# A change to a kernel

A Trainium2 kernel in raw Bass. Each change is traced through the code before it is run; then its result is given, and at the end why.

## The inputs

From the reference program:

~~~python
D_MODEL = 1024
BATCH = 1
SEQ = 512
DEPTH = 2
N_A_LAYERS = DEPTH // 2
N_B_LAYERS = DEPTH - N_A_LAYERS
SSM_EXPAND = 2
D_INNER = SSM_EXPAND * D_MODEL
SSM_HEAD_DIM = 64
SSM_HEADS = D_INNER // SSM_HEAD_DIM
SSM_GROUPS = 4
SSM_STATE = 128
CONV_WIDTH = 4
CHUNK = 256
CONV_DIM = D_INNER + 2 * SSM_GROUPS * SSM_STATE
SSM_IN_DIM = D_INNER + CONV_DIM + SSM_HEADS
MLA_HEADS = 16
QK_NOPE = 64
QK_ROPE = 32
V_HEAD = 64
Q_LORA = 384
KV_LORA = 256
ROPE_BASE = 10000.0
Q_BLOCK = 128
MLA_IN_DIM = Q_LORA + MLA_HEADS * V_HEAD
EPS = 1e-6
DEPTH_2 = 1
GRID_W = 64
CTX_LEN = 256
HEAD_DIM = 128
N_Q_HEADS = 8
N_KV_HEADS = 2
Q_PER_KV = N_Q_HEADS // N_KV_HEADS
ROPE_THETA = 10000.0
GLA_HEADS = 4
GLA_DK = D_MODEL // (2 * GLA_HEADS)
GLA_DV = D_MODEL // GLA_HEADS
GLA_GATE_RANK = 16
GLA_GATE_NORM = 16.0
GLA_CHUNK = 64
D_FF = 4 * D_MODEL
N_CTX_GROUPS = 6
D_IN = int(sum(IN_SIZES))
IN_OFFSETS = tuple(int(o) for o in np.cumsum(IN_SIZES)[:-1])
_drawn_inputs = setup_inputs
def setup_inputs(seed=0):
    out = dict(first_inputs(seed))
    for name, value in second_inputs(seed + 1).items():
        if name != "x":
            out[name + "_2"] = value
    return out
def setup_inputs(seed=0):
    import zlib
    import numpy as np
    out = dict(_drawn_inputs(seed))
    spreads = {}
    factors = {'g_pre': 4.94,
     'ssm_conv_b': 5.26,
     'ssm_g_out': 7.669,
     'kv_g_in': 8.0,
     'kv_g_latent': 8.0,
     'mla_g_q': 8.0,
     'g_final': 5.455,
     'ctx_2': 3.895,
     'c_ctx_2': 3.172,
     'norm1_2': 8.0,
     'q_norm_2': 8.0,
     'k_norm_2': 8.0,
     'w_gk_fwd_2': 5.293,
     'b_gk_fwd_2': 27.152,
     'w_gk_bwd_2': 4.656,
     'b_gk_bwd_2': 24.318,
     'gla_norm_2': 26.761,
     'norm2_2': 17.282,
     'ssm_D': 3.173}
    for name, (base, spread) in spreads.items():
        noise = np.random.default_rng([zlib.crc32(name.encode()), seed]).standard_normal(out[name].shape)
        drawn = base * np.exp(spread * noise) if base else spread * noise
        out[name] = jnp.asarray(drawn.astype(out[name].dtype))
    for name, factor in factors.items():
        out[name] = (out[name] * factor).astype(out[name].dtype)
    return out
~~~

## The kernel

This version passes the check below. Parts that the changes do not touch are left out, as marked.

~~~python
import numpy as np
import concourse.bass as bass
from concourse import mybir
from concourse.alu_op_type import AluOpType as ALU
from contextlib import ExitStack, contextmanager
F32 = mybir.dt.float32
F32R = mybir.dt.float32r
BF16 = mybir.dt.bfloat16
I32 = mybir.dt.int32
U8 = mybir.dt.uint8
ACT = mybir.ActivationFunctionType
AX = mybir.AxisListType
P = 128
T = 512
TT = T // P
D = 1024
# ... lines 17 to 34 left out
QLC, KVC = QL // P, KVL // P
QUAD = 4
CTX = 256
# ... lines 38 to 47 left out
GLH, DK, DV = 4, 128, 256
# ... lines 49 to 74 left out
ADA_STEPS = 4
# ... lines 76 to 153 left out
NORM_AT = _norm_table()
@contextmanager
def trips(eng, n):
    if n == 1:
        yield 0
    else:
        with eng.Fori(0, n) as i:
            yield i
class Steps:
    def __init__(self, eng, sem):
        self.eng, self.sem, self.n, self.base = eng, sem, 0, 0
# ... lines 165 to 167 left out
    def wait(self):
        self.eng.wait_ge(self.sem, self.base + self.n)
# ... lines 170 to 175 left out
def _build(nc, ins, out):
    KB = 1024
    ctx = ExitStack()
    with ctx:
        base = -(-nc.sbuf_base // 32) * 32
        SLAB = 222 * KB
        ctx.enter_context(nc.sbuf_tensor("slab", [P, SLAB // 4], F32))
# ... lines 183 to 196 left out
        def sem(name):
            if name not in sems:
                sems[name] = ctx.enter_context(nc.semaphore(name))
            return sems[name]
# ... lines 201 to 248 left out
        def bank(n, parts=slice(0, P), cols=slice(0, T)):
            return ps[parts, n, cols]
        ARENA, ARENA_END = 155 * KB, 208 * KB
        rows_at = fixed.at
        after = Region(ARENA_END, SLAB)
# ... lines 254 to 276 left out
        def count_ahead(eng, who):
            for name in COUNTED_AHEAD[who]:
                eng.sem_inc(sem(name), AHEAD)
# ... lines 280 to 287 left out
        def here(eng):
            eng.sem_inc(sem("waits_ended"), 1)
# ... lines 290 to 500 left out
        def split_high(act, stage, i, n, size=None):
# ... lines 502 to 504 left out
            if stage in HEAD_STAGES:
                for source, hi, _ in by_head(stage, s):
                    ins_ = nc.scalar.activation(hi, source, ACT.Copy)
                ins_.then_inc(hi_ready, 1)
                return
            nc.scalar.activation(flat(wh, s, size), flat(raw, s, size), ACT.Copy).then_inc(hi_ready, 1)
# ... lines 511 to 531 left out
        def accumulate(dst, w_hi, w_lo, x_hi, x_lo, before=None, ks=None, low=None):
# ... lines 533 to 542 left out
        def project(dst, stage, n, x_hi, x_lo, k, m, cols=None, before=None, ks=None, low=None):
            s, cols = slot(stage, n), cols or slice(0, m)
            vh, vl = flat(wh, s, k * m, k), flat(wl, s, k * m, k)
            return accumulate(dst, [vh[:, j, cols] for j in range(k)], [vl[:, j, cols] for j in range(k)],
                              [x_hi(j) for j in range(k)], [x_lo(j) for j in range(k)], before, ks,
                              None if low is None else lambda j: low(j, m))
        def done(eng, k, count=None, of=None):
            if of is not None:
                eng.wait_ge(of, count)
            eng.sem_inc(stage_done, 1)
            eng.wait_ge(stage_done, 3 * k)
# ... lines 554 to 615 left out
        def norm_high(act, name, dst, shift=None, n=T, at_=0, count=None):
            written = NORM_AT[name][2] + at_
            for j in range(count or NORM_AT[name][4]):
                act.wait_ge(norm_v_ready, written + j + 1)
                if shift is None:
                    ins = nc.scalar.activation(dst(j), normed_at_(name, written + j, n), ACT.Copy)
# ... lines 622 to 648 left out
        def norm_chunk(eng, name, at_=0):
            return lambda k: eng.wait_ge(norm_lo, NORM_AT[name][2] + at_ + k + 1)
        def norm_written(eng, name):
            eng.wait_ge(norm_lo, NORM_AT[name][2] + NORM_AT[name][4])
# ... lines 653 to 665 left out
        def load_rows(eng, sources):
            for name, col in sources:
                v = as_rows(ins[name])
                eng.dma_start(vrows[col % P:col % P + v.shape[0], col // P, :], v).then_inc(rows_in, 16)
# ... lines 670 to 676 left out
        def pe_start(pe):
# ... lines 678 to 692 left out
            for t, rows in enumerate((127, 128, 10)):
                ins_ = nc.tensor.transpose(bank(7)[:, t * P:t * P + rows], vrows[0:rows, t, :], ident[0:rows, 0:rows])
# ... lines 695 to 851 left out
        def act_start(act):
# ... lines 853 to 855 left out
            for c in range(DC):
                act.wait_ge(sem("x_turned"), c + 1)
                nc.scalar.activation(resid[:, c], bank(3 + c % 2), ACT.Copy).then_inc(sem("x_copied"), 1)
# ... lines 859 to 865 left out
        def act_mamba(act):
# ... lines 867 to 874 left out
            def take_conv(stage, i, g, n):
# ... lines 876 to 880 left out
                nc.scalar.activation(conv_in[:, n, PAD:PAD + T], bank(n % 2), ACT.Copy).then_inc(acc_free[n % 2], 1)
                split_ahead(act, stage, i, n)
            def take_ctx(c):
                act.wait_ge(sem("ctx_turned"), c // 2 + 1)
                nc.scalar.activation(ctx_f[:, c:c + 2].rearrange("p c t -> p (c t)"), bank(CTX_BANKS[c // 2]), ACT.Copy).then_inc(sem("ctx_copied"), 1)
# ... lines 886 to 962 left out
            def high(g, p):
                act.wait_ge(sem("gv_ready"), g * 4 + p + 1)
                nc.scalar.activation(bh[:, normed_at(g) + p], bank(2 + p % 2), ACT.Copy).then_inc(sem("ghi_ready"), 1)
# ... lines 966 to 977 left out
            for g in range(GROUPS - 1):
# ... lines 979 to 988 left out
                nc.scalar.activation(zs[:, 0], bank(0), ACT.Copy).then_inc(acc_free[0], 1)
# ... lines 990 to 1075 left out
        def dve_mamba(dve):
# ... lines 1077 to 1153 left out
            def modulate(m):
# ... lines 1155 to 1160 left out
                for k in range(2):
                    if k:
                        st.wait()
                    for a in range(2):
# ... lines 1165 to 1167 left out
                        else:
                            last = pair == ADA_STEPS - 1 and k == 1
                            ins_ = nc.vector.scalar_tensor_tensor(mod_part[:, block % 2, a] if last else o, w, scale, o, ALU.mult, ALU.add)
# ... lines 1171 to 1204 left out
            def heads(g):
                def take(pair):
                    take_y(pair)
                    take_gate(pair)
# ... lines 1209 to 1216 left out
                for h in range(GH):
# ... lines 1218 to 1225 left out
                    if h % 2 and h >= 3:
                        take((h - 3) // 2)
# ... lines 1228 to 1233 left out
                take(3)
# ... lines 1235 to 1337 left out
        def pe_mla(pe):
# ... lines 1339 to 1377 left out
            def project_q(u, piece, ks=range(QLC)):
                s, m = slot("mla_q", u), QLC * QUAD * NOPE
                part, cols = (slice(m, m + QLC * P), slice(0, P)) if piece == 0 else (slice(0, m), slice((piece - 1) * P, piece * P))
# ... lines 1381 to 1386 left out
                ins_ = accumulate(bank(b), [vh[:, k, cols] for k in range(QLC)], [vl[:, k, cols] for k in range(QLC)],
# ... lines 1388 to 1497 left out
        def act_mla(act):
# ... lines 1499 to 1530 left out
            def take_k(u):
                for pr in range(2):
                    act.wait_ge(sem("k_projected"), 2 * u + pr + 1)
                    nc.scalar.activation(keys[0][0:NOPE, 2 * u + pr], bank(pr, slice(0, NOPE)), ACT.Copy).then_inc(sem("k_taken"), 1)
                    nc.scalar.activation(keys[1][0:NOPE, 2 * u + pr], bank(pr, slice(NOPE, P)), ACT.Copy).then_inc(sem("k_taken"), 1)
                    act.wait_ge(sem("k_taken"), 4 * u + 2 * pr + 2)
                    act.sem_inc(acc_free[pr], 1)
            def take_q(u, piece):
                act.wait_ge(*((sem("q_projected"), 2 * u + piece + 1) if piece < 2 else (unit_done, unit("mla_q", 0, u) + 1 + CREDIT)))
                if piece == 0:
                    if u:
                        act.wait_ge(sem("q_roped"), QUAD * u)
                    nc.scalar.activation(q_rot[:], bank(0), ACT.Copy, scale=MLA_SCALE).then_inc(acc_free[0], 1)
# ... lines 1544 to 1547 left out
                nc.scalar.activation(query(h, slice(0, NOPE)), bank(b, slice(0, NOPE)), ACT.Copy, scale=MLA_SCALE).then_inc(sem("q_taken"), 1)
                nc.scalar.activation(query(h + 1, slice(0, NOPE)), bank(b, slice(NOPE, P)), ACT.Copy, scale=MLA_SCALE).then_inc(sem("q_taken"), 1)
# ... lines 1550 to 1560 left out
            def copy_turned(h, part):
# ... lines 1562 to 1565 left out
                for t in TURNS[part]:
                    ins_ = nc.scalar.activation(probs_t[h % 2][:, 0:t + 1, t * P:(t + 1) * P],
                                                bank(6 + part % 2)[:, n * P:n * P + SEEN[t]].rearrange("p (k n) -> p k n", n=P), ACT.Copy)
                    n += t + 1
                ins_.then_inc(sem("probs_copied"), 1)
            def gate_high(pair):
                act.wait_ge(sem("o_taken"), pair + 1)
                nc.scalar.activation(ah[:, pair], norm_v[:, 0], ACT.Copy).then_inc(sem("o_high"), 1)
# ... lines 1574 to 1615 left out
        def dve_mla(dve):
# ... lines 1617 to 1627 left out
            def sum_ctx():
                first, acc = NORM_AT["ctx"][1], norm_v[:, 2, 0:CTX]
                for j in range(first, first + DC):
                    dve.wait_ge(norm_sq_ready, j + 1)
                    if j > first:
                        dve.wait_ge(norm_sq_used, j)
                        nc.vector.tensor_tensor(acc, acc, norm_sq[:, j % 2, 0:CTX], ALU.add).then_inc(norm_sq_used, 1)
                    else:
                        nc.vector.tensor_copy(acc, norm_sq[:, j % 2, 0:CTX]).then_inc(norm_sq_used, 1)
# ... lines 1637 to 1841 left out
        before, before_c, total, total_e = [], [], [], []
# ... lines 1843 to 1849 left out
        MID = ("P1", "P5", "P6", "P3", "P7", "P2", "P4")
        MID_BANKS = ((2, 3), (4, 5), (2, 3), (4, 5), (2, 3), (6, 7), (2, 3))
        MID_BEGINS = (0, 1, 5)
        MID_FORMER = (-1, -4, 0, 1, 2, -2, 4)
        MID_QUARTER = ((0, 0), (1, 1), (0, 1), (0, 1), (1, 1), (0, 0), (1, 0))
        MID_SOURCE = (0, 0, 0, 3, 1, 2, 0)
        MID_UNITS = 2 * len(MID)
# ... lines 1857 to 1859 left out
        acc = at("acc", [P, TT, D], F32, 0)
# ... lines 1861 to 1869 left out
        COUNTS_ON = {"mid_high": ("exp_done", MH * TT), "mid_low": ("probs_ready", MH * TT),
                     "mid_done": ("probs_turned", 3 * MH), "quarters_summed": ("o_taken", MH // 2), "sums_ready": ("q_taken", MH),
                     "sums_high": ("probs_copied", 3 * MH), "sums_low": ("k_taken", MH)}
        def again(name, i=0, per=0, n=0):
            former, base_ = COUNTS_ON[name]
            return sem(former), i * per + (base_ + n)
        def counts(name):
            return sem(COUNTS_ON[name][0])
        def mid_unit(r, u):
            return 2 * r + u + 1
# ... lines 1880 to 1886 left out
        def mid_left(r, k, t):
            tok, late = slice(t * P, (t + 1) * P), slice(HALF + t * P, HALF + (t + 1) * P)
            return {"P1": (bh[:, k, tok], bl[:, k, tok]), "P2": (bh[:, DC // 2 + k, tok], bl[:, DC // 2 + k, tok]),
                    "P3": (sum_hi[:, S4, k, tok], sum_lo[:, S4, k, tok]), "P4": (bh[:, DC // 2 + k, late], bl[:, DC // 2 + k, late]),
                    "P5": (sum_hi[:, S1, k, tok], sum_lo[:, S1, k, tok]), "P6": (sum_hi[:, S2, k, tok], sum_lo[:, S2, k, tok]),
                    "P7": (bh[:, k, late], bl[:, k, late])}[MID[r]]
# ... lines 1893 to 1900 left out
        def pe_gqa(pe):
# ... lines 1902 to 1953 left out
            def scores(n):
# ... lines 1955 to 1966 left out
                for cols, dst in ((slice(0, T), bank(b)), (slice(T, TA), bank(b + 1)[:, 0:CTX])):
                    for k, (q, keys_) in enumerate(terms):
                        ins_ = nc.tensor.matmul(dst, q[:, j % 2, tile], keys_[:, j // QPK, cols], start=k == 0, stop=k == 2)
# ... lines 1970 to 2026 left out
        def act_gqa(act):
# ... lines 2028 to 2057 left out
            def high_k(n):
                act.wait_ge(sem("qk_ready"), k_at(n))
                nc.scalar.activation(k_hi[:, n], k_feat[:, n], ACT.Copy).then_inc(sem("qk_high"), 1)
            def high_q(j):
# ... lines 2062 to 2064 left out
                nc.scalar.activation(q_hi[:, j % 2], p_cos[:], ACT.Copy).then_inc(sem("qk_high"), 1)
# ... lines 2066 to 2072 left out
            def copy_turned(n):
# ... lines 2074 to 2076 left out
                nc.scalar.activation(g_probs_t[:, n % 2].rearrange("p k n -> p (k n)"), ps[:, 6:8].rearrange("p b n -> p (b n)")[:, 0:TA],
                                     ACT.Copy).then_inc(sem("g_copied"), 1)
            def high(j):
                act.wait_ge(sem("g_o"), TT * (j + 1))
                nc.scalar.activation(bh[:, j], bank(1), ACT.Copy).then_inc(sem("g_high"), 1)
            def stack_high(j):
                if j == 0:
                    nc.scalar.activation(wg_hi[:], wgk[:], ACT.Copy).then_inc(sem("decay_high"), 1)
                elif j == 1:
                    nc.scalar.activation(lr_s[QUARTER[1]], lr_s[QUARTER[0]].bitcast(F32), ACT.Copy).then_inc(sem("decay_high"), 1)
                elif j == 2:
                    for b in range(2):
                        act.wait_ge(acc_free[b], ACC0["lr"][b] + 2)
                    nc.scalar.activation(lr_s[QUARTER[3]], lr_s[QUARTER[2]].bitcast(F32), ACT.Copy).then_inc(sem("decay_high"), 1)
                elif j == 3:
                    nc.scalar.activation(wgs[QUARTER[2]], wg_hi[:].bitcast(F32), ACT.Copy).then_inc(sem("decay_high"), 1)
                elif j == 6:
                    act.wait_ge(sem("decay_low"), 2)
                    nc.scalar.activation(wgs[QUARTER[0]], wg_hi[:].bitcast(F32), ACT.Copy).then_inc(sem("decay_high"), 1)
            act.wait_ge(sem("lr_ctx"), 1)
            nc.scalar.activation(lr_s[QUARTER[0], T:TA], bank(1, slice(0, 32), slice(0, CTX)), ACT.Copy).then_inc(sem("decay_high"), 1)
            act.wait_ge(unit_done, unit("lr", 0, 0) + 1 + CREDIT)
            nc.scalar.activation(lr_s[QUARTER[0], 0:T], bank(0, slice(0, 32)), ACT.Copy).then_inc(sem("decay_high"), 1)
# ... lines 2100 to 2139 left out
        def dve_gqa(dve):
# ... lines 2141 to 2198 left out
            def lr_low(k, b, cols, src):
                dve.wait_ge(sem("decay_high"), k + 1)
                nc.vector.tensor_tensor(lr_s[QUARTER[2], cols], src, lr_s[QUARTER[0], cols].bitcast(F32), ALU.subtract).then_inc(acc_free[b], 1)
# ... lines 2202 to 2291 left out
        def act_branch(act, name):
            taken = sem(name + "_taken")
            late = 0
            def merged_high(c):
                nc.scalar.activation(merged_hi[:, c], merged[:, c], ACT.Copy).then_inc(sem("merged_high"), 1)
# ... lines 2297 to 2374 left out
        ORDER = (range(TT), range(TT - 1, -1, -1))
        DECAY_COLS = (slice(0, T), slice(T, TA))
        decay_bank = lambda h, c, part: bank(part if h else 4 + 2 * c + part)[:, 0:(T, CTX)[part]]
        def gla_free(eng, job, b):
            eng.wait_ge(acc_free[b], ACC0["gla"][b] + GLA_USE[job, b] + 1)
        def gla_taken(eng, job, b):
            eng.wait_ge(acc_free[b], ACC0["gla"][b] + GLA_USE[job, b] + 2)
        gla_sq = lambda h: pairs[0] if h == GLH - 1 else gated
        def gla_squares_sum(pe, h):
            last = h == GLH - 1
            pe.wait_ge(sem("gla_squared"), 2 * h + (1 if last else 2))
            pe.wait_ge(sem("level_taken"), (h + 1) * HEAD_LEVELS)
            for c in range(2 if last else 1):
                ins_ = nc.tensor.matmul(bank(5), ones[:], gla_sq(h)[:, c], start=c == 0, stop=c == 1 or not last)
            ins_.then_inc(sem("gla_sums"), 1)
        def pe_gla(pe):
            lows = {}
            def piece(job, part):
                kind, h, c = job
                if kind == "d":
                    if h:
                        gla_free(pe, job, part)
                    cols = DECAY_COLS[part]
                    nc.tensor.matmul(decay_bank(h, c, part), wgs[:, c, h * DK:(h + 1) * DK], lr_s[:, cols], start=True, stop=True).then_inc(sem("decay_in"), 1)
# ... lines 2399 to 2496 left out
        def act_gla(act):
            st = act_steps[0]
            mains = [job for job in GLA_UNITS if job[0] in "kv"]
            def evacuate(job, part):
# ... lines 2501 to 2512 left out
                if kind in "kv":
                    dst, off = (qk[s], T) if kind == "k" else (v_feat[c], 0)
                    if part == 1:
                        act.wait_ge(sem("gla_main"), mains.index(job) + 1)
                        nc.scalar.activation(dst[:, off:off + T], bank(0), ACT.Copy).then_inc(acc_free[0], 1)
                    elif part == 2:
                        act.wait_ge(unit_done, unit("gla", 0, n) + 1 + CREDIT)
                        nc.scalar.activation(dst[:, off + T:off + TA], bank(1)[:, 0:CTX], ACT.Copy).then_inc(acc_free[1], 1)
                        split_ahead(act, "gla", 0, n)
                elif part == 1:
                    act.wait_ge(unit_done, unit("gla", 0, n) + 1 + CREDIT)
                    if kind == "q":
                        nc.scalar.activation(qk[s][:, 0:T], bank(0), ACT.Copy, scale=DK ** -0.5).then_inc(acc_free[0], 1)
                    else:
                        if 0 < h < GLH - 1:
                            act.wait_ge(sem("gla_y"), 2 * h)
                        nc.scalar.activation(gos[h // 3][:, c], bank(c), ACT.Copy).then_inc(acc_free[c], 1)
# ... lines 2530 to 2568 left out
            def copy_k_hat(h, d):
# ... lines 2570 to 2572 left out
                nc.scalar.activation(k_hat_t[d][:, 0:TT].rearrange("p k n -> p (k n)"), bank(7), ACT.Copy)
                nc.scalar.activation(k_hat_t[d][:, TT:KT].rearrange("p k n -> p (k n)"), bank(6)[:, 0:CTX], ACT.Copy).then_inc(sem("k_hat_copied"), 1)
# ... lines 2575 to 2597 left out
            def high(h, cs):
                act.wait_ge(sem("gla_y"), 2 * h + cs[-1] + 1)
                ins_ = nc.scalar.activation(bh[:, 2 * h + cs[0]:2 * h + cs[-1] + 1].rearrange("p c n -> p (c n)"),
                                            gated[:, cs[0]:cs[-1] + 1].rearrange("p c n -> p (c n)"), ACT.Copy)
# ... lines 2602 to 2644 left out
        def dve_gla(dve):
# ... lines 2646 to 2688 left out
            def take(h, l):
                dve.wait_ge(sem("level_in"), h * HEAD_LEVELS + l + 2)
                dve.wait_ge(sem("level_taken"), h * HEAD_LEVELS + l + 1)
                nc.vector.copy_predicated(mix[:], level_mask[:, l].unsqueeze(1).broadcast_to([P, TT, P]),
                                          bank(5 - l % 2).rearrange("p (t n) -> p t n", n=P)).then_inc(sem("level_taken"), 1)
            def state(h, d, n):
# ... lines 2695 to 2700 left out
                else:
                    dve.wait_ge(sem("gla_state"), k - 1)
                    last = ORDER[d][n - 1]
                    nc.vector.scalar_tensor_tensor(s_state[:, d, n % 2], s_state[:, d, (n - 1) % 2], total_e[h % 2][:, d, last:last + 1],
                                                   bank(6 + d)[:, 0:DV], ALU.mult, ALU.add).then_inc(sem("gla_state"), 1)
            def copy_v(h, k):
                dve.wait_ge(sem("v_turned2"), h * 3 + k + 1)
                nc.vector.tensor_copy(vt[:, 2 * k:2 * k + 2].rearrange("p k d -> p (k d)"), bank(6 + k % 2)).then_inc(sem("vt_copied"), 1)
            def hat(h, d):
                dve.wait_ge(sem("factors"), h * 2 + d + 1)
                nc.vector.tensor_tensor(hats[d][:], hats[d][:], qk[h % 2][:], ALU.mult).then_inc(sem("k_hat_ready"), 1)
            def sum_squares(h):
                dve.wait_ge(sem("gla_squared"), 2 * h + 1)
                nc.vector.tensor_tensor(gla_sq(h)[:, 0], gla_sq(h)[:, 0], gla_sq(h)[:, 1], ALU.add).then_inc(sem("gla_squared"), 1)
            def scaled(h):
                dve.wait_ge(sem("gla_rstd"), h + 1)
                if h == GLH - 1:
                    dve.wait_ge(sem("gla_low"), 2 * h)
                for c in range(2):
                    ins_ = nc.vector.scalar_tensor_tensor(gated[:, c], bank(2 + c), V(V_GLAN + c), rstd[:], ALU.mult, ALU.mult)
                ins_.then_inc(sem("gla_scaled"), 1)
            def gate_outputs(h, cs):
                dve.wait_ge(sem("gla_scaled"), h + 1)
                dve.wait_ge(sem("gla_silu"), h + 1)
                part = slice(cs[0], cs[-1] + 1)
                nc.vector.tensor_tensor(gated[:, part], gated[:, part], gos[h // 3][:, part], ALU.mult).then_inc(sem("gla_y"), len(cs))
            def low(h, cs):
                dve.wait_ge(sem("gla_y"), 2 * h + cs[-1] + 1)
                dve.wait_ge(sem("gla_high"), 2 * h + cs[-1] + 1)
                part = slice(2 * h + cs[0], 2 * h + cs[-1] + 1)
                nc.vector.tensor_tensor(bl[:, part], gated[:, cs[0]:cs[-1] + 1], bh[:, part].bitcast(F32), ALU.subtract).then_inc(sem("gla_low"), len(cs))
            def head(h):
                more = h + 1 < GLH
                if h:
                    dve.wait_ge(sem("gla_o"), h)
                copy_v(h, 0)
                copy_v(h, 1)
                if h:
                    sum_squares(h - 1)
                gla_taken(dve, ("q", h, 0), 0)
                products(h, 0)
                distances(h, 1)
                copy_v(h, 2)
                dve.wait_ge(sem("level_in"), h * HEAD_LEVELS + 1)
                nc.vector.scalar_tensor_tensor(mix[:], bank(4).rearrange("p (t n) -> p t n", n=P), 2.0,
                                               ident[:].unsqueeze(1).broadcast_to([P, TT, P]), ALU.mult, ALU.mult).then_inc(sem("level_taken"), 1)
                hat(h, 0)
                for l in range(NL):
                    if l + 1 < NL:
                        products(h, l + 1)
                    if l == 0:
                        hat(h, 1)
                    if l + 2 < NL:
                        distances(h, l + 2)
                    elif l == NL - 2 and more:
                        distances(h + 1, 0)
                    if 2 <= l < 2 + TT:
                        for d in range(2):
                            state(h, d, l - 2)
                    take(h, l)
                    if l == 0 and h:
                        scaled(h - 1)
                    if more:
                        for d, part in {2: ((0, 0),), 3: ((0, 1),), 4: ((1, 0), (1, 1))}.get(l, ()):
                            gate_sums(h + 1, d, part)
                if h:
                    gate_outputs(h - 1, (0, 1))
                    low(h - 1, (0, 1))
            for d in range(2):
                for part in range(2):
                    gate_sums(0, d, part)
            st.wait()
            distances(0, 0)
            for h in range(GLH):
                head(h)
            scaled(GLH - 1)
            for c in range(2):
                gate_outputs(GLH - 1, (c,))
            for c in range(2):
                low(GLH - 1, (c,))
# ... lines 2781 to 2786 stand in the diff
            with trips(pe, UNITS["out"][2]) as i:
                for n in range(2):
                    low = unit_high(pe, "out", i, n)
                    pe.wait_ge(acc_free[n], i + (ACC0["out"][n] + 1))
                    project(bank(n), "out", n, chunk(merged_hi), chunk(merged_lo), DC, P, before=merged_chunk if n == 0 else None, low=low).then_inc(unit_done, 1)
            def turn_resid(k):
                t, half, b = OUT_TURNS[k]
                for c in range(DC // 2):
                    ins_ = nc.tensor.transpose(bank(b)[:, c * P:(c + 1) * P], resid[:, half * (DC // 2) + c, t * P:(t + 1) * P], ident[:])
                ins_.then_inc(sem("out_turned"), 1)
            for c in range(DC):
                ins_ = nc.tensor.matmul(bank(2 + c // 4)[:, c % 4 * P:(c % 4 + 1) * P], ones[:], gate_diag[:, c], start=True, stop=True)
            ins_.then_inc(sem("out_turned"), 1)
            for k in range(3):
                turn_resid(k)
            norm_pe_summed(pe, "norm2", norm_v[:, 1])
            pe.wait_ge(sem("out_copied"), 1)
            turn_resid(3)
            for b in range(2):
                pe.wait_ge(acc_free[b], ACC0["out"][b] + 1 + 4)
            turn_resid(4)
            stay_busy(1, 10)
            per_bank = 4
            def product(i, r):
                first, goes_on = isinstance(i, int) and i == 0, r not in MID_BEGINS
                for u in range(2):
                    vh, vl = mid_slot(r, u)
                    pe.wait_ge(*again("mid_high", i, MID_UNITS, mid_unit(r, u)))
                    if MID[r] in ("P1", "P2") and u == 0:
                        pe.wait_ge(sem("hid_low"), i * DC + DC - (MID[r] == "P1") + AHEAD)
                    elif MID[r] == "P5":
                        pe.wait_ge(*again("sums_low", i, DC // 2, MID_KS * (u + 1)))
                    for t in range(2):
                        dst = bank(MID_BANKS[r][t])
                        if u == 0 and (MID_FORMER[r] >= 0 or not first):
                            pe.wait_ge(sem("o_free"), i * MID_UNITS + 2 * MID_FORMER[r] + t + 1)
                        for n in range(MID_KS):
                            k = MID_KS * u + n
                            x_hi, x_lo = mid_left(r, k, t)
                            nc.tensor.matmul(dst, x_hi, vh[:, n], start=k == 0 and r in MID_BEGINS, stop=False, skip_group_check=goes_on)
                            nc.tensor.matmul(dst, x_lo, vh[:, n], start=False, stop=False, skip_group_check=goes_on)
                            if t == n == 0:
                                pe.wait_ge(*again("mid_low", i, len(mid_lows), mid_lows.index((r, u)) + 1))
                            ins_ = nc.tensor.matmul(dst, x_hi, vl[:, n], start=False, stop=k == DC // 2 - 1, skip_group_check=goes_on)
                        if u == 1 and t == 0:
                            ins_.then_inc(sem("out_turned"), 1)
                    ins_.then_inc(counts("mid_done"), 1)
            def block(i):
                first = isinstance(i, int) and i == 0
                if first:
                    lows = [unit_high(pe, "mlp", 0, n) for n in range(2)]
                    for n in range(2):
                        pe.wait_ge(acc_free[n], ACC0["mlp"][n] + 1)
                    ready = norm_chunk(pe, "norm2")
                    for k in range(DC + 1):
                        if k < DC:
                            done_0 = project(bank(0), "mlp", 0, chunk(ah), chunk(al), DC, P, before=ready, ks=[k], low=lows[0])
                            if k == DC - 1:
                                done_0.then_inc(unit_done, 1)
                        if k:
                            done_1 = project(bank(1), "mlp", 1, chunk(ah), chunk(al), DC, P, ks=[k - 1], low=lows[1])
                    done_1.then_inc(unit_done, 1)
                for n in range(2 if first else 0, DC):
                    if first and 4 <= n < 7:
                        if n > 4:
                            pe.wait_ge(sem("out_copied"), n - 3)
                        turn_resid(n + 1)
                    low = unit_high(pe, "mlp", i, n)
                    pe.wait_ge(acc_free[n % 2], i * per_bank + (ACC0["mlp"][n % 2] + 1 + n // 2))
                    project(bank(n % 2), "mlp", n, chunk(ah), chunk(al), DC, P, low=low).then_inc(unit_done, 1)
                if first:
                    pe.wait_ge(sem("out_copied"), 9)
                for r in range(len(MID)):
                    product(i, r)
            mlp_blocks(pe, block)
        def mlp_blocks(eng, block):
            block(0)
            with eng.Fori(1, UNITS["mlp"][2] - 1) as i:
                block(i)
            block(UNITS["mlp"][2] - 1)
        def act_end(act):
            with trips(act, UNITS["out"][2]) as i:
                for n in range(2):
                    split_ahead(act, "out", i, n)
                    act.wait_ge(acc_free[n], i + (ACC0["out"][n] + 2))
                    square_chunk(act, "norm2", col(resid, i * 2 + n), n)
            nc.scalar.preload_act_table_set(LN_EXP)
            norm_act(act, "norm2", None, D)
            norm_high(act, "norm2", chunk(ah), lambda j: mod[:, 3 * DC + j, 0:1])
            def load_quarter(i, q):
                if not (isinstance(i, int) and i == 0):
                    act.wait_ge(*again("mid_low", i, len(mid_lows)))
                    act.wait_ge(*again("quarters_summed", i, 8))
                here(act)
                k0, cols = DC // 2 * (q // 2), slice(T * (q % 2), T * (q % 2 + 1))
                src = mlp2[:, bass.ds(i, 1), k0:k0 + DC // 2, cols].rearrange("p a k n -> p (a k) n")
                act.dma_start(quarters[:, q], src).then_inc(quarter_in[q], 16)
            def mid_high(i, r, u):
                if MID[r] in ("P1", "P3", "P2"):
                    act.wait_ge(quarter_in[MID_SOURCE[r]], i * 16 + (QUARTER_FIRST + 16))
                else:
                    act.wait_ge(*again("quarters_summed", i, 8, {"P5": 1, "P7": 3, "P6": 5, "P4": 7}[MID[r]] + u))
                if r >= 2:
                    act.wait_ge(*again("mid_done", i, MID_UNITS, mid_unit(r - 2, u)))
                elif r == 1:
                    act.wait_ge(unit_done, i * DC + (unit("mlp", 0, DC - 2 + u) + 1 + CREDIT))
# ... lines 2893 to 2898 stand in the diff
                nc.scalar.activation(bh[:, m, HALF:T], sums[:, S3], ACT.Copy).then_inc(counts("sums_high"), 1)
            def hidden_square(i, n):
                act.wait_ge(acc_free[n % 2], i * 4 + (ACC0["mlp"][n % 2] + 1 + n // 2 + 1))
                act.wait_ge(sem("hid_low"), i * DC + max(n - 2, 0) + AHEAD)
                act.wait_ge(*again("sums_ready", i, 2 * DC, 4 * ((n - 3) // 2) + 4 if n >= 3 else 0))
                nc.scalar.activation(norm_v[:, n % 3], norm_sq[:, n % 2], ACT.Square).then_inc(sem("hid_ready"), 1)
            def block(i):
                for q in (0, 1, 3):
                    load_quarter(i, q)
                for n in range(DC):
                    act.wait_ge(unit_done, i * DC + (unit("mlp", 0, n) + 1 + CREDIT))
                    act.wait_ge(sem("hid_ready"), i * DC + max(n - 1, 0) + AHEAD)
                    nc.scalar.activation(norm_sq[:, n % 2], bank(n % 2), ACT.Relu).then_inc(acc_free[n % 2], 1)
                    if n < DC - 2:
                        split_ahead(act, "mlp", i, n)
                    hidden_square(i, n)
                    c, tok = hidden(n), slice(0, T if n % 2 else HALF)
                    act.wait_ge(sem("hid_ready"), i * DC + n + 1 + AHEAD)
                    nc.scalar.activation(bh[:, c, tok], norm_v[:, n % 3, tok], ACT.Copy).then_inc(sem("hid_high"), 1)
                    if n == 1:
                        for u in range(2):
                            mid_high(i, 0, u)
                    elif n == 2:
                        load_quarter(i, 2)
                    elif n >= DC - 2:
                        mid_high(i, 1, n - DC + 2)
                    if n % 2:
                        sums_high(i, n // 2)
# ... lines 2927 to 2932 stand in the diff
                        split_ahead(act, "mlp", i, n)
            mlp_blocks(act, block)
        def dve_end(dve):
            st = dve_steps[0]
            nc.vector.tensor_tensor(gate_diag[:], ident[:].unsqueeze(1).broadcast_to([P, DC, P]), mod[:, 5 * DC:6 * DC, 0:1].broadcast_to([P, DC, P]), ALU.mult)
            sums_clear(dve, "norm2")
            with trips(dve, UNITS["out"][2]) as i:
                st.enter(i, 1)
                dve.wait_ge(acc_free[1], i + (ACC0["out"][1] + 1))
                st(nc.vector.tensor_copy(gate_pair[:], mod[:, bass.ds(i * 2 + 2 * DC, 2), 0]))
                st.wait()
                for n in range(2):
                    dve.wait_ge(unit_done, i * 2 + (unit("out", 0, n) + 1 + CREDIT))
                    o = col(resid, i * 2 + n)
                    nc.vector.scalar_tensor_tensor(o, bank(n), gate_pair[:, n:n + 1], o, ALU.mult, ALU.add).then_inc(acc_free[n], 1)
                    sum_chunk(dve, "norm2", i * 2 + n, n)
            st.leave(UNITS["out"][2])
            sums_end(dve, "norm2")
            def copy_resid(k):
                t, half, b = OUT_TURNS[k]
                dve.wait_ge(sem("out_turned"), k + 2)
                nc.vector.tensor_copy(o_tok[:, t, half * T:(half + 1) * T], bank(b)).then_inc(sem("out_copied"), 1)
            dve.wait_ge(sem("out_turned"), 1)
            nc.vector.tensor_copy(gate_rows[:], ps[:, 2:4].rearrange("p b n -> p (b n)")).then_inc(sem("out_copied"), 1)
            for b in range(2):
                dve.wait_ge(acc_free[b], ACC0["out"][b] + 1 + 4)
            norm_dve(dve, "norm2", chunk(resid), lambda j: gain2[:, j:j + 1], chunk(ah), chunk(al), lambda j: mod[:, 3 * DC + j, 0:1])
            dve.wait_ge(norm_lo, NORM_AT["norm2"][2] + DC)
            copy_resid(0)
            copy_resid(1)
            COPIES = {0: (2, 3), 1: (4,), 4: (5,), 5: (6,), 6: (7,)}
            def mid_low(i, r, u):
                dve.wait_ge(*again("mid_high", i, MID_UNITS, mid_unit(r, u)))
                hi, lo = mid_slot(r, u)
                nc.vector.tensor_tensor(lo, mid_source(r, u), hi.bitcast(F32), ALU.subtract).then_inc(counts("mid_low"), 1)
            def quarter_sum(i, n, u, dst, src, read_by):
                if read_by is not None:
                    dve.wait_ge(*again("mid_low", i, len(mid_lows), mid_lows.index((read_by, u)) + 1))
                if n:
                    dve.wait_ge(*again("quarters_summed", i, 8, 2 * n))
                part = slice(MID_KS * u, MID_KS * (u + 1))
                nc.vector.tensor_tensor(quarters[:, dst, part], quarters[:, src, part], quarters[:, dst, part],
                                        ALU.subtract).then_inc(counts("quarters_summed"), 1)
            def landed(i, q):
                dve.wait_ge(quarter_in[q], i * 16 + (QUARTER_FIRST + 16))
            def hidden_sums(i, m):
                early, late = norm_v[:, 2 * m % 3], norm_v[:, (2 * m + 1) % 3]
                a11, a21, a12, a22 = early[:, 0:HALF], early[:, HALF:T], late[:, 0:HALF], late[:, HALF:T]
                dve.wait_ge(sem("hid_ready"), i * DC + 2 * m + 2 + AHEAD)
                dve.wait_ge(*again("sums_high", i, DC // 2, m))
                dve.wait_ge(*again("sums_low", i, DC // 2, m))
                ready = counts("sums_ready")
                nc.vector.tensor_tensor(sums[:, S1], a21, a22, ALU.add).then_inc(ready, 1)
                nc.vector.tensor_tensor(sums[:, S3], a11, a21, ALU.subtract).then_inc(ready, 1)
                dve.wait_ge(*again("sums_ready", i, 2 * DC, 4 * m + 1))
                nc.vector.tensor_tensor(sums[:, S2], sums[:, S1], a11, ALU.subtract).then_inc(ready, 1)
                dve.wait_ge(*again("sums_ready", i, 2 * DC, 4 * m + 3))
                nc.vector.tensor_tensor(sums[:, S4], a12, sums[:, S2], ALU.subtract).then_inc(ready, 1)
            def sums_low(i, m):
                dve.wait_ge(*again("sums_high", i, DC // 2, m + 1))
# ... lines 2993 to 3010 stand in the diff
                former = [q for q in range(r) if MID_QUARTER[q] == MID_QUARTER[r]]
                dve.wait_ge(sem("o_free"), i * MID_UNITS + (2 * former[-1] + t + 1 if former else 0))
                nc.vector.tensor_tensor(dst, dst, src, ALU.add).then_inc(sem("o_free"), 1)
            def gated_add(src, tile, cols):
                st(nc.vector.tensor_tensor(acc[:, tile, cols], src, gate_rows[:, cols], ALU.mult))
                st.wait()
                return nc.vector.tensor_tensor(o_tok[:, tile, cols], o_tok[:, tile, cols], acc[:, tile, cols], ALU.add)
            def former_blocks(i, r):
                dve.wait_ge(sem("o_free"), i * MID_UNITS)
                for t in range(2):
                    tile, cols = quarter_of(r, t)
                    st(gated_add(acc[:, tile, cols], tile, cols))
# ... lines 3023 to 3038 stand in the diff
                    if n == DC - 1:
                        mid_low(i, 1, 1)
                    c, tok = hidden(n), slice(0, T if n % 2 else HALF)
                    dve.wait_ge(sem("hid_high"), i * DC + n + 1)
                    nc.vector.tensor_tensor(bl[:, c, tok], norm_v[:, n % 3, tok], bh[:, c, tok].bitcast(F32), ALU.subtract).then_inc(sem("hid_low"), 1)
                    if n % 2:
                        sums_low(i, n // 2)
                    if isinstance(i, int) and i == 0:
# ... lines 3047 to 3053 stand in the diff
                    elif n == 4:
                        landed(i, 1)
                        for u in range(2):
                            quarter_sum(i, 0, u, 0, 1, 0)
                    elif n == 6:
                        landed(i, 3)
                        for u in range(2):
                            quarter_sum(i, 1, u, 1, 3, None)
                        mid_low(i, 1, 0)
                for u in range(2):
                    quarter_sum(i, 2, u, 0, 3, 1)
                for t in range(2):
                    taking(0, t)
                    mid_low(i, 2, t)
                for t in range(2):
                    taking(1, t)
                    mid_low(i, 3, t)
                landed(i, 2)
                for u in range(2):
                    quarter_sum(i, 3, u, 0, 2, 2)
                for t in range(2):
                    taking(2, t)
                    mid_low(i, 4, t)
                for t in range(2):
                    taking(3, t)
                    mid_low(i, 5, t)
                for t in range(2):
                    taking(4, t)
                    mid_low(i, 6, t)
                for r in (5, 6):
                    for t in range(2):
                        taking(r, t)
            mlp_blocks(dve, block)
        def sp_end(sp):
            for k, (r, t) in enumerate([(r, t) for r in (3, 4, 5, 6) for t in range(2)]):
                rows, half = MID_QUARTER[r]
                tile, cols = 2 * rows + t, slice(half * T, (half + 1) * T)
                sp.wait_ge(sem("out_copied"), 9 + k + 1)
                sp.dma_start(out[0, tile * P:(tile + 1) * P, cols], o_tok[:, tile, cols]).then_inc(stored, 16)
            sp.wait_ge(stored, 16 * 2 * TT)
        block = ctx.enter_context(nc.Block())
        @block.sync
        def _(sp):
            sp.dma_start(ident[:], ins["k_ident"]).then_inc(sem("ident_in"), 16)
            for k in range(2):
                half = slice(k * (D // 2), (k + 1) * (D // 2))
                sp.dma_start(x_tok[:, :, half], ins["x"][0].rearrange("(t p) d -> p t d", p=P)[:, :, half]).then_inc(tokens_in[k], 16)
            for stage in ("dt", "ssm_first"):
                load_unit(sp, stage, 0, 0)
            load_rows(sp, row_sources[0::2])
            sp.dma_start(ctx_tok[:], ins["ctx_2"][0].rearrange("(t p) d -> p t d", p=P)).then_inc(sem("ctx_in"), 16)
            sp.dma_start(small[:], ins["k_small"]).then_inc(sem("angle_in"), 16)
            sp.dma_start(pos_i[:], ins["positions"].broadcast_to([P, T])).then_inc(sem("angle_in"), 16)
            sp.dma_start(tables[:], ins["k_masks"]).then_inc(consts_in, 16)
            sp.dma_start(axcos[:], ins["k_axcos"]).then_inc(consts_in, 16)
            sp.dma_start(axsin[:], ins["k_axsin"]).then_inc(consts_in, 16)
            sp.dma_start(level_rows[:], ins["k_levels"]).then_inc(consts_in, 16)
            sp.dma_start(ssm_a[:, 0:1], ins["ssm_dt_bias"].rearrange("a h -> h a"), allow_slow_non_contiguous=True).then_inc(consts_in, 16)
            sp.dma_start(ssm_a[:, 1:2], ins["ssm_A_log"].rearrange("a h -> h a"), allow_slow_non_contiguous=True).then_inc(consts_in, 16)
            sp.dma_start(d_all[:], ins["ssm_D"].broadcast_to([P, NH])).then_inc(consts_in, 16)
            sp.wait_ge(sem("dve_steps"), 1)
            sp.dma_start(wgk[0:16, 0, :], ins["w_gk_fwd_2"][0]).then_inc(consts_in, 16)
            sp.dma_start(wgk[16:32, 1, :], ins["w_gk_bwd_2"][0]).then_inc(consts_in, 16)
            for stage in UNITS:
                _, per, n_trips, _ = UNITS[stage]
                with trips(sp, n_trips) as i:
                    for n in range(per):
                        if (stage, n) not in (("dt", 0), ("ssm_first", 0)):
                            load_unit(sp, stage, i, n)
            sp_end(sp)
        @block.gpsimd
        def _(pool):
            pool.sem_inc(lo_ready, LOW_PIECES * CREDIT)
            for stage in UNITS:
                _, per, n_trips, _ = UNITS[stage]
# ... lines 3129 to 3223 left out
~~~

## The check

Each version is built for the chip and then run in the instruction-level simulator with its race detector on. The run must end, and the outputs must be finite and agree with the reference within bounds. A version can fail by a data race, a semaphore race, a deadlock, NaN or inf, wrong values, a read of memory that it has not written, or a refusal by the build. The simulator fills memory that was never written with NaN and refuses most reads of bytes that still belong to an earlier tile.

## Change 1, to the kernel above

~~~diff
--- before.py
+++ after.py
@@ -2781,6 +2781,14 @@
             dve.wait_ge(sem("gla_low"), 2 * GLH)
             dve.wait_ge(acc_free[0], ACC0["branch_g"][0] + 1)
             done(dve, 6, ACC0["branch_g"][1] + 1, acc_free[1])
+        def quarter_of(r, t):
+            rows, cols = MID_QUARTER[r]
+            return 2 * rows + t, slice(cols * T, (cols + 1) * T)
+        def product_ready(eng, i, r, t):
+            if t == 0:
+                eng.wait_ge(sem("out_turned"), i * len(MID) + (9 + r + 1))
+            else:
+                eng.wait_ge(*again("mid_done", i, MID_UNITS, mid_unit(r, 1)))
         def pe_end(pe):
             def merged_chunk(k):
                 pe.wait_ge(sem("merged_low"), k + 1)
@@ -2893,6 +2901,10 @@
                 elif not (isinstance(i, int) and i == 0):
                     act.wait_ge(*again("mid_done", i, MID_UNITS, u - 1))
                 nc.scalar.activation(mid_slot(r, u)[0], mid_source(r, u), ACT.Copy).then_inc(counts("mid_high"), 1)
+            def first_take(i, r, t):
+                tile, cols = quarter_of(r, t)
+                product_ready(act, i, r, t)
+                nc.scalar.activation(acc[:, tile, cols], bank(MID_BANKS[r][t]), ACT.Copy).then_inc(sem("o_free"), 1)
             def sums_high(i, m):
                 act.wait_ge(*again("sums_ready", i, 2 * DC, 4 * m + 4))
                 nc.scalar.activation(sum_hi[:, :, m], sums[:, 0:3], ACT.Copy)
@@ -2927,6 +2939,9 @@
                 for r in range(2, len(MID)):
                     for u in range(2):
                         mid_high(i, r, u)
+                    if isinstance(i, int) and i and r < 5:
+                        for t in range(2):
+                            first_take(i, r - 2, t)
                 if not (isinstance(i, int) and i):
                     for n in range(DC - 2, DC):
                         act.wait_ge(*again("mid_done", i, MID_UNITS, mid_unit(5, n - DC + 2)))
@@ -2993,18 +3008,10 @@
                 nc.vector.tensor_tensor(sum_lo[:, :, m], sums[:, 0:3], sum_hi[:, :, m].bitcast(F32), ALU.subtract)
                 nc.vector.tensor_tensor(bl[:, m, HALF:T], sums[:, S3], bh[:, m, HALF:T].bitcast(F32),
                                         ALU.subtract).then_inc(counts("sums_low"), 1)
-            def product_ready(i, r, t):
-                if t == 0:
-                    dve.wait_ge(sem("out_turned"), i * len(MID) + (9 + r + 1))
-                else:
-                    dve.wait_ge(*again("mid_done", i, MID_UNITS, mid_unit(r, 1)))
-            def quarter_of(r, t):
-                rows, cols = MID_QUARTER[r]
-                return 2 * rows + t, slice(cols * T, (cols + 1) * T)
             def take(i, r, t):
                 tile, cols = quarter_of(r, t)
                 dst, src = acc[:, tile, cols], bank(MID_BANKS[r][t])
-                product_ready(i, r, t)
+                product_ready(dve, i, r, t)
                 if isinstance(i, int) and i == 0 and MID_QUARTER[r] not in MID_QUARTER[:r]:
                     nc.vector.tensor_copy(dst, src).then_inc(sem("o_free"), 1)
                     return
@@ -3023,16 +3030,21 @@
                     st.wait()
             def last_take(i, r, t):
                 tile, cols = quarter_of(r, t)
+                if r < 3:
+                    return
                 if r < len(MID) - 1:
                     take(i, r, t)
                     dve.wait_ge(sem("o_free"), i * MID_UNITS + 2 * r + t + 1)
                     gated_add(acc[:, tile, cols], tile, cols).then_inc(sem("out_copied"), 1)
                 else:
-                    product_ready(i, r, t)
+                    product_ready(dve, i, r, t)
                     gated_add(bank(MID_BANKS[r][t]), tile, cols).then_inc(sem("out_copied"), 1)
             def block(i):
                 last = isinstance(i, int) and i > 0
-                taking = lambda r, t: (last_take if last and r >= len(MID) - 4 else take)(i, r, t)
+                taking = lambda r, t: last_take(i, r, t) if last else take(i, r, t)
+                if last:
+                    for r in (6, 5, 4):
+                        former_blocks(i, r)
                 for n in range(DC):
                     if n % 2:
                         hidden_sums(i, n // 2)
@@ -3047,7 +3059,7 @@
                         for k in COPIES.get(n, ()):
                             copy_resid(k)
                     if n == 0 and last:
-                        former_blocks(i, len(MID) - 1)
+                        former_blocks(i, 3)
                     elif n == 2:
                         for u in range(2):
                             mid_low(i, 0, u)
~~~

### Trace

1. The hunks, in order.
 - `quarter_of` and `product_ready` move out; the latter now takes `eng`. Semaphores `out_turned` and `mid_done`.
 - ACT gains `first_take(i, r, t)`: it copies bank `MID_BANKS[r][t]` over `acc` and increments `o_free`.
 - ACT's last `block` calls `first_take(i, r - 2, t)` for r = 2, 3, 4, after `mid_high(i, r, u)`, so for products 0, 1, 2.
 - DVE drops its own helpers; `take` passes `dve`.
 - DVE `last_take` returns for r < 3; the last block uses `last_take` for every r and runs `former_blocks` for 6, 5, 4 before the n loop.
 - At n == 0 `former_blocks(i, 3)` replaces `former_blocks(i, 6)`.

2. Arithmetic. Quarters by r are 0:(0,0), 1:(1,1), 2:(0,1), 3:(0,1), 4:(1,1), 5:(0,0), 6:(1,0). Formerly the last block added products 0, 1, 2 into `acc` holding the earlier blocks. Now `former_blocks` on 6, 5, 4, 3 covers all four quarters, once each, folding the earlier sums into `o_tok`. Then `first_take` overwrites `acc` with the first partial product, `take` adds the second, and `gated_add` adds the result to `o_tok`. Product 6 goes straight from its bank. Each contribution enters once, so the values agree if the order holds.

3. Does `former_blocks` see finished sums and a filled `o_tok`? It waits `o_free >= i * MID_UNITS`, which is 14·i, the count of all earlier takes. `o_tok` is filled by `copy_resid` in block 0 on the same engine. Its writes precede all the takes that this wait counts, and `former_blocks` ends each tile in `st.wait()`. `gated_add` has the mult counted in `st` and a wait before the add. No trouble there.

4. Can `first_take` overwrite `acc` while DVE still reads it for `former_blocks`? DVE reaches `mid_low(i, 0, u)` at n == 2, after the `st.wait()` of every `former_blocks`. PE's `product(i, 0)` waits `again("mid_low", ...)` before its third matmul, and ACT waits for the end of that product by `out_turned`. The chain DVE, PE, ACT orders all four quarters before the first overwrite.

5. Legality. ACT reads fp32 PSUM and writes fp32 SBUF with `ACT.Copy`, which the Trainium skill lists as allowed accesses for ScalarE. `acc` columns of width T match a 512-column bank. `ACT.Copy` is already used on banks everywhere.

6. Deadlock on the last trip? ACT order is `mid_high(2)`, `first_take(0)`, `mid_high(3)`, `first_take(1)`, `mid_high(4)`, `first_take(2)`, `mid_high(5)`, `mid_high(6)`. Product 2 needs `o_free` +1, +2 (`MID_FORMER` 0), given by `first_take(0)`; product 3 needs +3, +4, given by `first_take(1)`; product 4 needs +5, +6, given by `first_take(2)`. Each `first_take(r)` needs only product r, already required by the preceding `mid_high(r + 2)` through `mid_done`. DVE no longer stalls on products 0 to 2, so its `mid_low` come no later. No cycle appears.

7. Now the counting on `o_free`. Before, DVE alone incremented it, in order, 14 per block. In the last block ACT gives six increments, for (0,0), (0,1), (1,0), (1,1), (2,0), (2,1), and DVE the rest, starting with `take(i, 3, 0)`. Write the values relative to 14·i. Is every threshold met only by the intended increment?
 - `take(i, 3, 0)` has former = [2] and waits 2·2 + 0 + 1 = 5, with no DVE increment yet in this block: it means ACT finished (2,0). It also waits `out_turned` for product 3, t = 0.
 - It then increments `o_free`. ACT's (2,1) is not required by the wait for 5.
 - `last_take` next waits 2·3 + 0 + 1 = 7. Six from ACT and one from DVE make 7, so this one demands everything and DVE's later steps are sound: `take(i, 3, 1)` waits 6 after that, and takes 4 and 5 need less.

8. PE is a different matter. For product 4, u = 0, `pe.wait_ge(sem("o_free"), i * MID_UNITS + 2 * MID_FORMER[r] + t + 1)` with `MID_FORMER[4]` = 2 gives 5 for t = 0 and 6 for t = 1. The 6 is meant to say that bank 3, holding product 2's t = 1, has been read by `first_take(i, 2, 1)`. The value 6 can be reached by ACT's five plus (2,1), or by ACT's five plus DVE's `take(i, 3, 0)`.

9. Does anything order ACT's (2,1) before DVE's (3,0)? DVE waits for `o_free` 5 and product 3's t = 0 half. Product 3 waits 3 and 4, and `mid_high`/`mid_low` of r = 3; none lies behind (2,1). ACT issues (2,1) after (2,0), so having seen (2,0) says nothing of (2,1). The `mid_low(i, 4, t)` before it depends on `mid_high(i, 4, t)`, which ACT issues ahead of `first_take(i, 2, ...)`; `mid_low(i, 5, t)` comes after `taking(3, t)` in DVE order. Product 4 itself needs `mid_high(4)` and `mid_low(4)`, again earlier than (2,1).

10. Does another PE wait cover it? Product 4's t = 0 wait of 5 covers only (2,0). PE has only product 3's own t = 1 matmuls between signalling `out_turned` and reaching product 4, and those need no further ACT step. So on a permitted schedule PE writes bank 3 while ACT still reads it, which the Trainium skill lists as a bank collision between engines. In ordinary timing ACT's short copy probably finishes during product 3, so values and bank accesses may look fine; the unordered increments remain.

11. Other thresholds. Product 6 waits 9 and 10 (`MID_FORMER` 4): DVE's wait of 7 comes before its second increment, so all ACT increments lie under these, and the remainder is DVE alone. Product 5 uses −2, pointing into the preceding block. Values 1 to 5 precede any DVE increment. Only 6 is ambiguous.

12. Forecast: the arithmetic, the `acc` overwrite order and progress hold. The fault is PE's wait for 6 on `o_free`, which unordered increments from ACT and DVE can both meet. A semaphore race is reported first; the dependent bank 3 data race is only its consequence on a slow ACT.

Verdict before the run: it fails with a semaphore race (chance of passing: 13 in 100).

### Result

The version failed with a semaphore race.

~~~text
SemaphoreRace: DVE (I-17600) increments semaphore 210:o_free from 48 to 49 and is not ordered after PE (I-10534)'s wait for it >= 48, which can be met by Activation (I-14050) (incremented it to 48) and also by this update: on hardware the wait may pass after either.
~~~

## Trying a fix

Steps 7 to 9 found it. With i = 3 the base is 42: PE's 48 is product 4's six, Activation's 48 is `first_take(i, 2, 1)`, and DVE's 49 is `take(i, 3, 0)`, held only to 47. DVE must see 48 before its first increment.

~~~diff
--- before.py
+++ after.py
@@ -3033,4 +3033,6 @@
                 if r < 3:
                     return
+                if (r, t) == (3, 0):
+                    dve.wait_ge(sem("o_free"), i * MID_UNITS + 6)
                 if r < len(MID) - 1:
                     take(i, r, t)
~~~

Before DVE's first increment of the last block, the value 48 can come only from ACT's six, so every DVE increment follows those PE counted. The new wait needs product 2 and `mid_high` of product 4, whose DVE inputs all stand earlier, so no cycle appears. Later thresholds keep their numbers. The remaining risk is a second fault hidden by this one, perhaps in lines left out. Chance of passing: 90 in 100.

The patched version passed the check.

The run confirms that the added wait closes the race, with no second fault showing; the patched version was not run on a chip. It is a cure: PE's threshold keeps its number, and DVE's increments in the last block now all follow ACT's six. It gives up one overlap: `take(i, 3, 0)` can no longer run beside ACT's copy of product 2's second half. No other printed `o_free` threshold needs mending.

## Why change 1 failed

The message reports that DVE's increment can also meet PE's wait and is not ordered after it. Such an increment races when it is ordered neither after the wait nor after the increments that the wait counted, and DVE, held only to 47, was ordered after neither. Before the change DVE alone incremented `o_free`, so one engine's order protected each threshold.

A chip could be harmed (not run): product 4 accumulates into bank 3 while ACT may still read it. The Trainium skill's PSUM page says that raises a collision, and colliding reads mostly get wrong data.

The trace in hindsight. Steps 7 to 9 decided it. Recounting the thresholds 3, 4, 5, 6, 7, 9 and 10 confirms that only 6 was ambiguous.

Step 4 is false in one clause: "ACT waits for the end of that product by `out_turned`". That count comes at `u == 1 and t == 0`, the end of the first half only; the end of the product comes through `mid_done`. Its ordering still holds, since PE's wait for `mid_low` precedes both.

Three smaller slips change no conclusion. Step 3 puts the `copy_resid` calls in block 0, but `copy_resid(0)` and `copy_resid(1)` come before it. Step 6's "its `mid_low` come no later" is not so for `mid_low(i, 0, u)`: three more `former_blocks` now stand ahead of it, which makes no cycle. Step 7's "14 per block" was 12 in the last block, where product 6 increments only `out_copied`.

Step 10's "probably finishes" is a timing guess. The bank 3 overlap named there has the same cause, and the patched version lacks it, because 6 is now reached only after ACT's last copy. The passing run supports steps 2 to 6 on values and progress in the simulator.

To carry over. When a change moves some increments of a shared counting semaphore to a second engine, check for each threshold that neither engine's increments can stand in for a missing one of the other's; here DVE's wait for five of ACT's six left one such stand-in.
